# A change to a kernel

A Trainium2 kernel in Tile. Each change is traced through the code before it is run; then its result is given, and at the end why.

## The inputs

From the reference program:

~~~python
D_MODEL = 1024
BATCH = 1
SEQ = 256
DEPTH = 2
EPS = 1e-6
MLA_HEADS = 8
MLA_Q_LORA = 256
MLA_KV_LORA = 128
MLA_NOPE = 128
MLA_ROPE = 64
MLA_V = 128
MLA_QK = MLA_NOPE + MLA_ROPE
MLA_IN = MLA_Q_LORA + MLA_KV_LORA + MLA_ROPE
ROPE_THETA = 10000.0
Q_BLOCK = 128
MLSTM_HEADS = 8
MLSTM_V = D_MODEL // MLSTM_HEADS
MLSTM_QK = MLSTM_V // 2
MLSTM_QK_TOT = MLSTM_HEADS * MLSTM_QK
MLSTM_V_TOT = MLSTM_HEADS * MLSTM_V
MLSTM_IN = 2 * MLSTM_QK_TOT + MLSTM_V_TOT + D_MODEL + 2 * MLSTM_HEADS
MLSTM_CHUNK = 64
CONV_W = 4
GATE_CAP = 15.0
D_FF = 7 * D_MODEL // 2
N_EXPERTS = 8
TOP_K = 2
N_EVEN = (DEPTH + 1) // 2
N_ODD = DEPTH // 2
kernel_name = 'hybrid_mla_mlstm_moe_trunk'
~~~

The reference program's inputs, by name, type and shape:

~~~text
x: float32 [1, 256, 1024]
positions: int32 [1, 256]
norm_mix: float32 [2, 1024]
norm_ffn: float32 [2, 1024]
final_norm: float32 [1024]
mla_w_in: float32 [1, 1024, 448]
mla_q_norm: float32 [1, 256]
mla_w_qb: float32 [1, 256, 1536]
mla_kv_norm: float32 [1, 128]
mla_w_kvb: float32 [1, 128, 2048]
mla_w_out: float32 [1, 1024, 1024]
mlstm_w_in: float32 [1, 1024, 3088]
mlstm_conv_w: float32 [1, 4, 1024]
mlstm_conv_b: float32 [1, 1024]
mlstm_gate_b: float32 [1, 16]
mlstm_head_norm: float32 [1, 1024]
mlstm_w_out: float32 [1, 1024, 1024]
ffn_w_gate: float32 [1, 1024, 3584]
ffn_w_up: float32 [1, 1024, 3584]
ffn_w_down: float32 [1, 3584, 1024]
moe_router: float32 [1, 1024, 8]
moe_w_gate: float32 [1, 8, 1024, 3584]
moe_w_up: float32 [1, 8, 1024, 3584]
moe_w_down: float32 [1, 8, 3584, 1024]
~~~

## The kernel

This version passes the check below. Parts that the changes do not touch are left out, as marked.

~~~python
from contextlib import ExitStack
from functools import partial
import numpy as np
import concourse.bass as bass
import concourse.tile as tile
from concourse import mybir
from concourse.masks import make_identity
from concourse._compat import with_exitstack
F32 = mybir.dt.float32
F32R = mybir.dt.float32r
BF16 = mybir.dt.bfloat16
I32 = mybir.dt.int32
AF = mybir.ActivationFunctionType
OP = mybir.AluOpType
AX = mybir.AxisListType
P = 128
S = 256
NT = S // P
D = 1024
KB = D // P
EPS = 1e-6
HEADS = 8
Q_LORA, KV_LORA, NOPE, ROPE, VD = 256, 128, 128, 64, 128
QK = NOPE + ROPE
MLA_IN = Q_LORA + KV_LORA + ROPE
DFF = 3584
NCH = DFF // 512
NE = 8
MASKED = -1e30
SHIFT = 1000.0
TWO_PI = 6.283185307179586
NB_RAW = 9
NB_HI = 4
NB_LO = 4
AHEAD = 3
WARM1 = 0
PER = 1
POOL = 0
WARM2 = 2
FIRST = 2
SECOND = 3
T_LAG = 2
START0 = 5
START1 = 1
START2 = 6
START3 = 2
START4 = 4
EARLY = (4, 0, 0), (4, 0, 1), (0, 0, 0), (0, 0, 1)
def _parts_of_two_pi():
    parts, rest = [], TWO_PI
    for bits in (8, 8, 8):
        m, e = np.frexp(rest)
        piece = float(np.ldexp(np.floor(m * 2**bits), e - bits))
        parts.append(piece)
        rest -= piece
    parts.append(float(np.float32(rest)))
    return parts
@with_exitstack
def trunk(ctx: ExitStack, tc: tile.TileContext, out, rope_inv, x, positions, norm_mix, norm_ffn,
# ... lines 60 to 63 left out
    one = ctx.enter_context(tc.tile_pool(name="one", bufs=1))
    weights = ctx.enter_context(tc.tile_pool(name="weights", bufs=1))
    big = ctx.enter_context(tc.tile_pool(name="big", bufs=1))
    work = ctx.enter_context(tc.tile_pool(name="work", bufs=2))
    psum = ctx.enter_context(tc.tile_pool(name="psum", bufs=1, space=bass.MemoryType.PSUM))
    count = [0]
    def uniq(name):
        count[0] += 1
        return f"{name}_{count[0]}"
    def const(shape, dtype, name):
        return one.tile(shape, dtype, name=name, tag=name)
    def bigt(shape, dtype, name):
        return big.tile(shape, dtype, name=uniq(name), tag="big", bufs=6)
    SHARED = {"lat": "hid", "qr": "act", "rope_u": "ye_hi", "rope_v": "ye_lo", "pr": "act", "pT": "hid",
              "conv": "hid", "qks": "act", "y": "hid",
              "pack0": "hT_hi", "pack1": "hT_lo", "pack2": "ye_hi", "pos_i": "oh", "pos_f": "oh", "ang": "ohT", "turns": "ohT",
              "rows": "hT_hi", "rb": "oh", "g_rows": "oh", "nM": "ye_hi", "gr": "ohT", "Mr": "ohT"}
    def tmp(shape, dtype, name):
        tag = SHARED.get(name, name)
        return work.tile(shape, dtype, name=uniq(name), tag=tag, bufs={"act": 3, "junk": 1}.get(tag, 2))
    def ps(tag, shape, dtype=F32):
        return psum.tile(shape, dtype, name=uniq("ps_" + tag), tag=tag, bufs=4)
    def load(src, shape, key=None):
        if key in early:
            return early.pop(key)
        n = int(np.prod(shape[1:]))
        t = weights.tile([P, 2048], F32, name=uniq("raw"), tag="raw", bufs=NB_RAW)
        v = t[:, :n]
        if len(shape) == 3:
            v = v.rearrange("p (k c) -> p k c", k=shape[1])
        nc.sync.dma_start(v, src)
        return v
    early = {}
    held = []
    chores = []
    def load_early(src, key):
        early[key] = bigt([P] + list(src.shape[1:]), F32, "early")
        nc.gpsimd.dma_start(early[key], src)
    class Stream:
        def __init__(self):
            self.items, self.ready, self.later, self.at = [], [], [], 0
        def piece(self, src, shape, use, after=None, key=None):
            raw = []
            def get(j):
                if not raw:
                    raw.append(load(src, shape, key))
                v = raw[0]
                return split(v[:, 2 * j:2 * j + 2] if shape[1] == 4 else v[:, j])
            self.items.append((lambda: get(0), lambda w: use(0, w), None))
            self.items.append((lambda: get(1), lambda w: use(1, w), after))
        def fill(self, upto):
            while len(self.ready) < upto and self.at + len(self.ready) < len(self.items):
                self.ready.append(self.items[self.at + len(self.ready)][0]())
        def soon(self, n, f):
            self.later.append([n, f])
# ... lines 119 to 131 left out
    def split(v, sub=nc.vector):
        shape = list(v.shape)
        n = int(np.prod(shape[1:]))
        hi = weights.tile([P, 1024], F32R, name=uniq("whi"), tag="whi", bufs=NB_HI)[:, :n]
        lo = weights.tile([P, 1024], F32R, name=uniq("wlo"), tag="wlo", bufs=NB_LO)[:, :n]
        if len(shape) == 3:
            hi = hi.rearrange("p (k c) -> p k c", k=shape[1])
            lo = lo.rearrange("p (k c) -> p k c", k=shape[1])
        for _ in range(PER):
            if chores:
                chores.pop(0)()
        with ExitStack() as order:
            if held:
                for ins in held.pop(0):
                    order.enter_context(tc.issue_after(ins))
            nc.scalar.copy(hi, v)
            if sub:
                sub.tensor_sub(lo, v, hi.bitcast(F32))
        return hi, lo
    def mm3(o, l, r, start, stop):
        nc.tensor.matmul(o, l[0], r[0], start=start, stop=False)
        nc.tensor.matmul(o, l[0], r[1], start=False, stop=False)
        nc.tensor.matmul(o, l[1], r[0], start=False, stop=stop)
    def cols(w):
        return w.rearrange("(k p) c -> p k c", p=P)
    ident = const([P, P], F32, "ident")
    make_identity(nc, ident)
    xs = const([P, NT, D], F32, "xs")
# ... lines 160 to 162 left out
    PACKS = [("pack0", [(norm_mix[0:1].rearrange("l (b p) -> (l b) p", p=P), 8)]),
# ... lines 164 to 169 left out
    NCOL = 83
    COL_MIX0, COL_Q, COL_KV, COL_FFN, COL_MIX1, COL_CW, COL_CB, COL_HN = 0, 8, 10, 11, 27, 35, 67, 75
    packs = []
    def load_pack(i, queue):
        name, parts = PACKS[i]
        n = sum(rows for _, rows in parts)
        pack = tmp([n, P], F32, name)
        at_row = 0
        for src, rows in parts:
            queue.dma_start(pack[at_row:at_row + rows], src)
            at_row += rows
        packs.append((pack, n))
    load_pack(0, nc.scalar)
    pos_i = tmp([NT, P], I32, "pos_i")
    nc.gpsimd.dma_start(pos_i, positions.rearrange("o (b p) -> (o b) p", p=P))
    inv = const([P, ROPE // 2], F32, "inv")
    nc.scalar.dma_start(inv, rope_inv.to_broadcast([P, ROPE // 2]))
    raw_in = [load(cols(mla_w_in[0])[:, 4 * i:4 * i + 4], [P, 4, MLA_IN]) for i in range(2)]
    load_pack(1, nc.sync)
    raw_qb = [load(cols(mla_w_qb[0])[:, k], [P, HEADS * QK]) for k in range(2)]
    raw_kvb = load(mla_w_kvb[0], [P, HEADS * (NOPE + VD)])
    load_pack(2, nc.sync)
    gate_b = const([P, 2 * HEADS], F32, "gate_b")
    nc.gpsimd.dma_start(gate_b, mlstm_gate_b.to_broadcast([P, 2 * HEADS]))
    raw_g = const([P, KB, 2 * HEADS], F32, "raw_g")
    nc.sync.dma_start(raw_g, cols(mlstm_w_in[0])[:, :, 3072:3088])
    filler = const([P, 512], BF16, "filler")
    nc.vector.memset(filler, 1.0)
    def keep_warm(n):
        p = ps("b", [P, 512])
        for _ in range(n):
            nc.tensor.matmul(p, filler[:, :P], filler, start=True, stop=True)
    keep_warm(START0)
    identb = const([P, P], BF16, "identb")
    nc.gpsimd.tensor_copy(identb, ident)
    maskq = const([P, 3, P], BF16, "maskq")
    masks = const([P, 3, P], BF16, "masks")
    for m, sign in ((maskq, 1), (masks, -1)):
        nc.gpsimd.memset(m, 0.0)
        for b in (0, 2):
            nc.gpsimd.affine_select(out=m[:, b], in_=m[:, b], compare_op=OP.is_ge, fill=MASKED, base=0,
                                    pattern=[[-sign, P]], channel_multiplier=sign)
    upto = const([P, P], F32, "upto")
    nc.gpsimd.memset(upto, 1.0)
    nc.gpsimd.affine_select(out=upto, in_=upto, compare_op=OP.is_ge, fill=0.0, base=0,
                            pattern=[[1, P]], channel_multiplier=-1)
    ones = const([P, P], F32, "ones")
    nc.gpsimd.memset(ones, 1.0)
    beforeb = const([P, P], BF16, "beforeb")
    nc.gpsimd.memset(beforeb, 1.0)
    nc.gpsimd.affine_select(out=beforeb, in_=beforeb, compare_op=OP.is_gt, fill=0.0, base=0,
                            pattern=[[1, P]], channel_multiplier=-1)
    onesb = const([P, P], BF16, "onesb")
    nc.gpsimd.memset(onesb, 1.0)
    slots = const([P, S], F32, "slots")
    nc.gpsimd.iota(slots, pattern=[[1, S]], base=-int(SHIFT), channel_multiplier=0,
                   allow_small_or_imprecise_dtypes=True)
    earlier = const([P, NE, NE], F32, "earlier")
    nc.gpsimd.memset(earlier, 1.0)
    nc.gpsimd.affine_select(out=earlier, in_=earlier, compare_op=OP.is_gt, fill=0.0, base=0,
                            pattern=[[1, NE], [-1, NE]], channel_multiplier=0)
    R = 32 + HEADS
    gg = const([P, NT, R], F32, "gg")
# ... lines 233 to 238 left out
    def to_columns(i, c0):
        pack, n = packs[i]
        p = ps("b", [P, n])
        nc.tensor.transpose(p, pack, ident[:n, :n])
        nc.vector.tensor_copy(col[:, c0:c0 + n], p)
    def gain(i):
        return col[:, i:i + 1]
# ... lines 246 to 269 left out
    def rsqrt(ssq, scales, name):
        y, steps = rsqrt_steps(ssq, scales, name)
        for step in steps:
            step()
        return y
    def square_sum(src, acc):
        junk = tmp([P, 1024], BF16, "junk")[:, :int(np.prod(src.shape[1:]))]
        nc.scalar.activation(junk, src, AF.Square, accum_out=acc)
    class Turned:
        def __init__(self, gain0):
            self.gain0, self.p = gain0, {}
        def turn(self, b, h):
            for k in range(4 * h, 4 * h + 4):
                if b == 0 and k % 2 == 0:
                    self.p[k // 2] = ps("a", [P, 2, S])
                nc.tensor.transpose(self.p[k // 2][:, k % 2, b * P:(b + 1) * P], xs[:, b, k * P:(k + 1) * P], ident)
        def parts(self, h):
            if h == 0:
                self.pair = bigt([P, KB, S], F32R, "xT_hi"), bigt([P, KB, S], F32R, "xT_lo")
            for k in (4 * h, 4 * h + 2, 4 * h + 1, 4 * h + 3):
                last = gain_split(self.pair[0][:, k:k + 1], self.pair[1][:, k:k + 1], self.p[k // 2][:, k % 2:k % 2 + 1],
                           self.gain0 + k)
            held[:] = [[(), last], [(), held[-1] if held else (), last, last]][h]
        def done(self, b, h):
            if h == 1:
                for bb in range(NT):
                    self.turn(bb, b)
                self.parts(b)
            if (b, h) == (1, 1):
                self.ssq = tmp([P, NT], F32, "turned_s")
                for bb in range(NT):
                    square_sum(xs[:, bb], self.ssq[:, bb:bb + 1])
        def rsqrt(self, name):
            return rsqrt(self.ssq, [(0, NT, D)], name)
    def gain_split(hi, lo, t, i):
        n = t.shape[1]
        for j in range(n):
            first = nc.scalar.activation(hi[:, j], t[:, j], AF.Copy, scale=gain(i + j))
            second = nc.vector.scalar_tensor_tensor(lo[:, j], t[:, j], gain(i + j), hi[:, j].bitcast(F32),
                                                    op0=OP.mult, op1=OP.subtract)
        return first.ins, second.ins
    def tok(pair, k, b):
        return pair[0][:, k, b * P:(b + 1) * P], pair[1][:, k, b * P:(b + 1) * P]
    def at(pair, *idx):
        return pair[0][idx], pair[1][idx]
    def add_to_x(p, b, h):
        nc.vector.tensor_add(xs[:, b, h * 512:(h + 1) * 512], p, xs[:, b, h * 512:(h + 1) * 512])
    def in_order():
        return tc.manual_schedule(engines={nc.tensor.engine, nc.vector.engine, nc.scalar.engine})
    class Out:
        def __init__(self, w, done=None):
            self.w, self.done = w, done
            self.acc = {(b, h): ps("b", [P, 512]) for b in range(NT) for h in range(2)}
        def rows(self, i, pair, then=None):
            raw = load(cols(self.w)[:, 2 * i:2 * i + 2], [P, 2, D])
            wps = [split(raw[:, kk]) for kk in range(2)]
            if then:
                then()
            final = i == KB // 2 - 1
            order = [(kk, h, b) for kk in range(2) for h in range(2) for b in range(NT)]
            if final:
                order.sort(key=lambda o: o[1:])
            for kk, h, b in order:
                mm3(self.acc[b, h], tok(pair, kk, b), at(wps[kk], slice(None), slice(h * 512, h * 512 + 512)),
                    i + kk == 0, final and kk == 1)
                if final and kk == 1:
                    add_to_x(self.acc[b, h], b, h)
                    if self.done:
                        self.done(b, h)
    def rope_steps(dst, src, cb, sb, n, on=nc.vector):
        H = ROPE // 2
        cb = cb[:, None, :].to_broadcast([P, n, H])
        sb = sb[:, None, :].to_broadcast([P, n, H])
        steps = []
        for half, cu, cv, op in ((slice(0, H), cb, sb, on.tensor_sub), (slice(H, ROPE), sb, cb, on.tensor_add)):
            u = tmp([P, HEADS, H], F32, "rope_u")[:, :n]
            v = tmp([P, HEADS, H], F32, "rope_v")[:, :n]
            steps += [partial(on.tensor_mul, u, src[:, :, :H], cu),
                      partial(on.tensor_mul, v, src[:, :, H:], cv),
                      partial(op, dst[:, :, half], u, v)]
        return steps
    def rope(*args):
        for f in rope_steps(*args):
            f()
# ... lines 354 to 356 left out
    pos_f = tmp([NT, P], F32, "pos_f")
# ... lines 358 to 370 left out
    ang = tmp([P, NT, ROPE // 2], F32, "ang")
    turns = tmp([P, NT, ROPE // 2], F32, "turns")
# ... lines 373 to 378 left out
    for part in _parts_of_two_pi():
# ... lines 380 to 382 left out
    rx, more = rsqrt_steps(ssq, [(0, NT, D)], "mix0")
    steps += more
    def step(n=1):
        for _ in range(min(n, len(steps))):
            steps.pop(0)()
    aT = bigt([P, KB, S], F32R, "xT_hi"), bigt([P, KB, S], F32R, "xT_lo")
    def x_block(k):
        gain_split(aT[0][:, k:k + 1], aT[1][:, k:k + 1], x_p[k // 2][:, k % 2:k % 2 + 1], COL_MIX0 + k)
        step(2)
# ... lines 392 to 394 left out
    def in_split(i, sub=nc.vector):
        w = split(raw_in[i // 2][:, 2 * (i % 2):2 * (i % 2) + 2], sub)
        step(2)
        return w
    def in_products(i, w, b):
        for l, r in ((0, 0), (1, 0), (0, 1)):
            for kk in range(2):
                k = 2 * i + kk
                nc.tensor.matmul(proj[b][:, :MLA_IN], aT[l][:, k, b * P:(b + 1) * P], w[r][:, kk],
                                 start=k + l + r == 0, stop=k == KB - 1 and r == 1)
    def q_split(k, half, sub=nc.vector):
        return split(raw_qb[k][:, half * 4 * QK:(half + 1) * 4 * QK], sub)
    QSUB = nc.gpsimd, nc.gpsimd
# ... lines 408 to 420 left out
    nc.scalar.activation(cos, turns, AF.Sin, scale=-1.0, bias=half_pi)
# ... lines 422 to 430 left out
    def lat_squares(b):
        square_sum(proj[b][:, :Q_LORA], ssq[:, b:b + 1])
        square_sum(proj[b][:, Q_LORA:Q_LORA + KV_LORA], ssq[:, NT + b:NT + b + 1])
# ... lines 434 to 454 left out
    scale = QK ** -0.5
    cq = const([P, NT, 2, ROPE // 2], F32, "cq")
# ... lines 457 to 462 left out
    def lat_block(k):
        gain_split(cT_hi[:, k:k + 1], cT_lo[:, k:k + 1], lat_p[k % 2][:, k // 2:k // 2 + 1], COL_Q + k)
# ... lines 465 to 471 left out
    def q_rotary(wq4, b):
        p = ps("a", [P, 4, ROPE])
        for k in range(2):
            mm3(p, tok(cT, k, b), at(wq4[k], slice(None), slice(None), slice(NOPE, QK)), k == 0, k == 1)
        return p
    def by_head(wq):
        return [tuple(w.rearrange("p (h c) -> p h c", h=4) for w in wk) for wk in wq]
    qr_first = [q_rotary(by_head(wq_first), b) for b in range(NT)]
    rows = tmp([P, 2, S], F32, "rows")
# ... lines 481 to 494 left out
    def rotary_key():
        kr_p = ps("b", [P, S])
        for b in range(NT):
            kr = tmp([P, 2, ROPE], F32, "kr")
            cx = tmp([P, 2, ROPE // 2], F32, "cx")
            for i, table in enumerate((cos, sin)):
                nc.vector.tensor_scalar(cx[:, i], table[:, b], rx[:, b:b + 1], None, op0=OP.mult)
            rope(kr, lats[b][:, 384:].rearrange("p (n c) -> p n c", n=2), cx[:, 0], cx[:, 1], 2)
            nc.tensor.transpose(kr_p[:, b * P:(b + 1) * P], kr, ident)
        nc.scalar.copy(krT[:ROPE, 0], kr_p[:ROPE])
        nc.scalar.copy(krT[ROPE:, 1], kr_p[ROPE:])
    vt = bigt([P, NT, D], F32, "vt")
    probs, outs = [], []
    def attend(h, pr, q, k):
# ... lines 509 to 523 left out
        for b in range(NT):
            blk = slice(b, 2 * b + 1)
            nc.vector.tensor_scalar(pr[:, blk], pr[:, blk], sm[:, b:b + 1], None, op0=OP.mult)
    def heads_out(h2):
        o = ps("a", [P, 2, S])
        for j in range(2):
# ... lines 530 to 537 left out
        hi = tmp([P, 2, S], F32R, "hT_hi")
        lo = tmp([P, 2, S], F32R, "hT_lo")
# ... lines 540 to 586 left out
    out_mla = Out(mla_w_out[0], x_ffn.done)
    for h2 in range(HEADS // 2):
        if h2 >= 2:
            outs.append(heads_out(h2))
        if h2:
            out_mla.rows(h2 - 1, outs[h2 - 1])
    with in_order():
        out_mla.rows(HEADS // 2 - 1, outs[-1])
    def ffn_gains():
        gains = []
        for h in range(2):
            gains.append(tmp([P, 512], F32, ("ye_hi", "ye_lo")[h]))
            nc.gpsimd.dma_start(gains[h], norm_ffn[1:2, h * 512:(h + 1) * 512].to_broadcast([P, 512]))
        return gains
    def router_pair(g):
        t = bigt([P, 2, D], F32, "wr")
        nc.gpsimd.dma_start(t, router_rows[None, 2 * g:2 * g + 2].to_broadcast([P, 2, D]))
        return t
    def times_ffn_gain(t, gains):
        for h in range(2):
            part = slice(h * 512, (h + 1) * 512)
            nc.gpsimd.tensor_mul(t[:, :, part], t[:, :, part], gains[h][:, None, :].to_broadcast([P, 2, 512]))
    def dot(acc, a, b):
        junk = tmp([P, 1024], BF16, "junk")
        nc.vector.tensor_tensor_reduce(junk, a, b, 1.0, 0.0, OP.mult, OP.add, acc)
    wr = [router_pair(g) for g in range(NE // 2)]
    gains = ffn_gains()
    for t in wr:
        times_ffn_gain(t, gains)
    wo_wr = const([P, KB, NE], F32, "wo_wr")
    x_wr = const([P, NT, NE], F32, "x_wr")
    w_out_piece = {}
    def out_dot(k, e):
        if k % 2 == 0 and e == 0:
            w_out_piece[0] = load(cols(mlstm_w_out[0])[:, k:k + 2], [P, 2, D])
        dot(wo_wr[:, k, e:e + 1], w_out_piece[0][:, k % 2], wr[e // 2][:, e % 2])
    chores += [partial(out_dot, k, e) for k in range(KB) for e in range(NE)]
    class Chunk:
        def __init__(self, aT, r, nb, wg, wu, wd, c, down, before):
            self.nb, self.wd, self.c, self.down = nb, wd, c, down
            self.hid = []
            act = []
            for which, w in enumerate((wg, wu)):
                p = [ps("a", [P, 512]) for _ in range(nb)]
                for i in range(2):
                    raw = load(cols(w)[:, 4 * i:4 * i + 4, c * 512:(c + 1) * 512], [P, 4, 512])
                    for k2 in range(2):
                        wp = split(raw[:, 2 * k2:2 * k2 + 2])
                        for b in range(nb):
                            for kk in range(2):
                                k = 4 * i + 2 * k2 + kk
                                mm3(p[b], tok(aT, k, b), at(wp, slice(None), kk), k == 0, k == KB - 1)
                for b in range(nb):
                    if which == 0:
                        a = tmp([P, 512], F32, "act")
                        nc.scalar.activation(a, p[b], AF.Silu, scale=r[:, b:b + 1])
                        act.append(a)
                    else:
                        hid = tmp([P, 512], F32, "hid")
                        nc.vector.scalar_tensor_tensor(hid, p[b], r[:, b:b + 1], act[b], op0=OP.mult, op1=OP.mult)
                        self.hid.append(hid)
                if which == 0 and before:
                    before.transposed()
        def transposed(self, tags=("hT_hi", "hT_lo")):
            self.parts = parts = []
            for b in range(self.nb):
                t = ps("a", [P, 4, P])
                for j in range(4):
                    nc.tensor.transpose(t[:, j], self.hid[b][:, j * P:(j + 1) * P], ident)
                hi = tmp([P, 4, P], F32R, tags[0])
                lo = tmp([P, 4, P], F32R, tags[1])
                nc.scalar.copy(hi, t)
                nc.vector.tensor_sub(lo, t, hi.bitcast(F32))
                parts.append((hi, lo))
        def finish(self, i):
            k = 4 * self.c + 2 * i
            raw = load(cols(self.wd)[:, k:k + 2], [P, 2, D])
            self.down(self.c, i, self.parts, [split(raw[:, kk]) for kk in range(2)])
# ... lines 665 to 667 left out
    x_mix = Turned(COL_MIX1)
    def dense_down(c, i, parts, wps):
        final = c == NCH - 1 and i == 1
        order = [(kk, h, b) for kk in range(2) for h in range(2) for b in range(NT)]
        if final:
            order.sort(key=lambda o: o[1:])
        for kk, h, b in order:
# ... lines 675 to 682 left out
    last = None
    for c in range(NCH):
        ch = Chunk(aT, r, NT, ffn_w_gate[0], ffn_w_up[0], ffn_w_down[0], c, dense_down, last)
        if last:
# ... lines 687 to 689 left out
            last.finish(1)
        last = ch
    last.finish(0)
    with in_order():
        last.finish(1)
    while chores:
        chores.pop(0)()
    aT = x_mix.pair
    w1 = mlstm_w_in[0]
    wg = weights.tile([P, KB, 2, 2 * HEADS], F32R, name=uniq("whi"), tag="whi", bufs=NB_HI)
    nc.scalar.copy(wg[:, :, 0], raw_g)
    nc.vector.tensor_sub(wg[:, :, 1], raw_g, wg[:, :, 0].bitcast(F32))
    qk = bigt([P, KB, S], F32, "qk")
    def by_channel(piece):
        p2 = [ps("a", [P, 2, S]) for _ in range(2)]
        for i in range(2):
            raw = load(cols(w1)[:, 4 * i:4 * i + 4, piece * 512:(piece + 1) * 512], [P, 4, 512])
            for k2 in range(2):
                wp = split(raw[:, 2 * k2:2 * k2 + 2])
                for j in range(4):
                    for kk in range(2):
                        k = 4 * i + 2 * k2 + kk
                        mm3(p2[j // 2][:, j % 2], at(wp, slice(None), kk, slice(j * P, (j + 1) * P)),
                            at(aT, slice(None), k), k == 0 and j % 2 == 0, k == KB - 1 and j % 2 == 1)
        return p2
    def convolved(c, p):
        src = tmp([P, S], F32, "qks")
        nc.vector.tensor_mul(src, p, rb)
        cv = tmp([P, S], F32, "conv")
        nc.scalar.activation(cv, src, AF.Identity, scale=gain(COL_CW + 3 * 8 + c), bias=gain(COL_CB + c))
        on = nc.vector
        for d in range(1, 4):
            on.scalar_tensor_tensor(cv[:, d:], src[:, :S - d], gain(COL_CW + (3 - d) * 8 + c), cv[:, d:],
                                    op0=OP.mult, op1=OP.add)
        nc.scalar.activation(qk[:, c], cv, AF.Silu)
    def x_dot(b, e):
        dot(x_wr[:, b, e:e + 1], xs[:, b], wr[e // 2][:, e % 2])
    gains = ffn_gains()
    def again(g):
        wr[g] = router_pair(g)
        times_ffn_gain(wr[g], gains)
    chores += [partial(x_dot, b, e) for e in range(4) for b in range(NT)]
    chores[4:4] = [partial(again, 2)]
    chores += [partial(again, 3)]
    chores += [partial(x_dot, b, e) for e in range(4, 8) for b in range(NT)]
    pq = by_channel(0)
    rx = x_mix.rsqrt("mix1")
    rb_p = ps("b", [P, S])
    for b in range(NT):
        nc.tensor.matmul(rb_p[:, b * P:(b + 1) * P], rx[:, b:b + 1].to_broadcast([P, P]), ident, start=True, stop=True)
    rb = tmp([P, S], F32, "rb")
    nc.scalar.copy(rb, rb_p)
    G = 2 * HEADS
    rows_p = ps("b", [2 * G, S])
# ... lines 744 to 747 left out
    g_rows = tmp([2 * G, S], F32, "g_rows")
# ... lines 749 to 757 left out
    nc.scalar.activation(gl, gl, AF.Tanh, scale=1.0 / 15.0)
# ... lines 759 to 773 left out
    gr = tmp([R, S], F32, "gr")
    nc.vector.tensor_copy(gr, gp)
    Mr = tmp([R, S], F32, "Mr")
    nc.vector.tensor_tensor_scan(Mr, gr, gr, 0.0, op0=OP.max, op1=OP.max)
    nM = tmp([R, 3, P], F32R, "nM")
# ... lines 779 to 791 left out
    pq = by_channel(1)
    def by_token(c0):
        pv = [ps("a", [P, 512]) for _ in range(NT)]
        for i in range(2):
            raw = load(cols(w1)[:, 4 * i:4 * i + 4, c0:c0 + 512], [P, 4, 512])
            for k2 in range(2):
                wp = split(raw[:, 2 * k2:2 * k2 + 2])
                for b in range(NT):
                    for kk in range(2):
                        k = 4 * i + 2 * k2 + kk
                        mm3(pv[b], tok(aT, k, b), at(wp, slice(None), kk), k == 0, k == KB - 1)
        return pv
    while chores:
        chores.pop(0)()
    wo_pair = const([P, KB, 2, NE], F32R, "wo_pair")
    nc.scalar.copy(wo_pair[:, :, 0], wo_wr)
    nc.vector.tensor_sub(wo_pair[:, :, 1], wo_wr, wo_pair[:, :, 0].bitcast(F32))
    vx = bigt([P, NT, HEADS, VD + 1], F32, "vx")
    nc.gpsimd.memset(vx[:, :, :, VD:], 1.0)
    for piece in range(2):
        pv = by_token(1024 + piece * 512)
        if piece == 0:
            for c in range(4):
                convolved(4 + c, pq[c // 2][:, c % 2])
        else:
            nc.scalar.activation(floor, floor, AF.Exp)
        for b in range(NT):
            nc.scalar.activation(vx[:, b, 4 * piece:4 * piece + 4, :VD], pv[b].rearrange("p (h c) -> p h c", h=4),
                                 AF.Copy, scale=rx[:, b:b + 1])
    wts = [bigt([P, 4, 3, P], F32, "wts") for _ in range(2)]
    for h in range(HEADS):
        e = ps("b", [P, 3, P])
        ef = e.rearrange("p a c -> p (a c)")
        nc.tensor.matmul(ef, identb, masks.rearrange("p a c -> p (a c)"), start=True, stop=False)
        nc.tensor.matmul(ef, pick[:, h:h + 1].to_broadcast([R, P]), nM.rearrange("p a c -> p (a c)"),
                         start=False, stop=True)
        ex = tmp([P, 3, P], F32, "pr")
        nc.scalar.activation(ex[:, 0:2], e[:, 0:2], AF.Exp, bias=gg[:, 0, h:h + 1])
        nc.scalar.activation(ex[:, 2], e[:, 2], AF.Exp, bias=gg[:, 1, h:h + 1])
        s = ps("b", [P, 3, P])
        part = slice((h % 2) * 64, (h % 2) * 64 + 64)
# ... lines 833 to 839 left out
    for h in range(HEADS):
# ... lines 841 to 850 left out
        hm.append(wt[:, 0:2])
        nc.vector.tensor_copy(hm[h], n[:, :, :VD])
    nc.vector.reciprocal(den, den)
    nc.vector.tensor_mul(hsq, hsq, den)
    nc.vector.tensor_mul(hsq, hsq, den)
    r = rsqrt(hsq, [(0, NT * HEADS, VD)], "head")
    nc.vector.tensor_mul(r, r, den)
    og = bigt([P, NT, D], F32, "og")
    for piece in range(2):
        pv = by_token(2048 + piece * 512)
        for b in range(NT):
            nc.scalar.activation(og[:, b, piece * 512:(piece + 1) * 512], pv[b], AF.Sigmoid, scale=rx[:, b:b + 1])
    for e, c, i in EARLY[:3]:
        load_early(cols(moe_w_down[0, e])[:, 4 * c + 2 * i:4 * c + 2 * i + 2], (e, c, i))
    x_gain = bigt([P, NT, D], F32, "x_gain")
    ssq_h = const([P, 2, NT], F32, "ssq_h")
    lg = const([P, NT, NE], F32, "lg")
    gt = const([P, NT, NE, NE], F32, "gt")
    eq = const([P, NT, NE, NE], F32, "eq")
    rank = const([P, NT, NE], F32, "rank")
    sel = const([P, NT, NE], BF16, "sel")
    slot = const([P, NT, NE], F32, "slot")
    gains = ffn_gains()
    def times_gain(b, h):
        part = slice(h * 512, (h + 1) * 512)
        nc.vector.tensor_mul(x_gain[:, b, part], xs[:, b, part], gains[h])
    def square(b, h):
        square_sum(xs[:, b, h * 512:(h + 1) * 512], ssq_h[:, h, b:b + 1])
    def compare():
        full = [P, NE, NE]
        for b in range(NT):
            other = lg[:, b][:, None, :].to_broadcast(full)
            mine = lg[:, b][:, :, None].to_broadcast(full)
            nc.vector.tensor_tensor(gt[:, b], other, mine, op=OP.is_gt)
            nc.vector.tensor_tensor(eq[:, b], other, mine, op=OP.is_equal)
            nc.vector.tensor_mul(eq[:, b], eq[:, b], earlier)
        nc.vector.tensor_add(gt, gt, eq)
        nc.vector.tensor_reduce(rank, gt, axis=AX.X, op=OP.add)
        nc.vector.tensor_scalar(sel, rank, 2.0, None, op0=OP.is_lt)
    l_rows = ps("a", [2 * NE, S])
    def logit_rows(i, pair):
        for j in range(2):
            k = 2 * i + j
            for n in range(2):
                nc.tensor.matmul(l_rows, wo_pair[:, k].rearrange("p a e -> p (a e)"), pair[n][:, j],
                                 start=k + n == 0, stop=k == KB - 1 and n == 1)
    def logit_copy():
        l_sb.append(tmp([2 * NE, S], F32, "g_rows"))
        nc.scalar.copy(l_sb[0], l_rows)
    l_sb, l_p, pp = [], [], []
    def logits():
        l_p.append(ps("a", [P, NT, 2, NE]))
        for b in range(NT):
            nc.tensor.transpose(l_p[0][:, b].rearrange("p a c -> p (a c)"), l_sb[0][:, b * P:(b + 1) * P],
                                ident[:2 * NE, :2 * NE])
        nc.vector.tensor_add(lg, x_wr, l_p[0][:, :, 0])
        nc.vector.tensor_add(lg, lg, l_p[0][:, :, 1])
        compare()
    def places():
        pp.append(ps("a", [P, 3, NE]))
        p = pp[0]
        nc.tensor.matmul(p[:, 0], beforeb, sel[:, 0], start=True, stop=True)
        nc.tensor.matmul(p[:, 1], onesb, sel[:, 0], start=True, stop=False)
        nc.tensor.matmul(p[:, 1], beforeb, sel[:, 1], start=False, stop=True)
        nc.tensor.matmul(p[:, 2], onesb, sel[:, 0], start=True, stop=False)
        nc.tensor.matmul(p[:, 2], onesb, sel[:, 1], start=False, stop=True)
        nc.vector.scalar_tensor_tensor(slot, sel, -SHIFT, p[:, 0:2], op0=OP.mult, op1=OP.add)
        ohs.append(one_hot(0, 0))
    ohs = []
    def one_hot(e, base):
        oh = tmp([P, NT, P], F32, "oh")
        for b in range(NT):
            nc.vector.tensor_scalar(oh[:, b], slots[:, base:base + P], slot[:, b, e:e + 1], None, op0=OP.is_equal)
        return oh
    def to_experts(b, h):
        times_gain(b, h)
        square(b, h)
        (logits, places, None, None)[2 * h + b] and (logits, places, None, None)[2 * h + b]()
    out_mlstm = Out(mlstm_w_out[0], to_experts)
    before = None
    for h2 in range(HEADS // 2):
        t = ps("a", [P, 2, S])
        y = tmp([P, 2, NT, VD], F32, "y")
        for j in range(2):
            h = 2 * h2 + j
            for b in range(NT):
                nc.vector.scalar_tensor_tensor(y[:, j, b], hm[h][:, b], r[:, 2 * h + b:2 * h + b + 1],
                                               og[:, b, h * VD:(h + 1) * VD], op0=OP.mult, op1=OP.mult)
                nc.tensor.transpose(t[:, j, b * P:(b + 1) * P], y[:, j, b], ident)
        hi = tmp([P, 2, S], F32R, "hT_hi")
        lo = tmp([P, 2, S], F32R, "hT_lo")
        gain_split(hi, lo, t, COL_HN + 2 * h2)
        if before:
            out_mlstm.rows(h2 - 1, before)
        before = hi, lo
        logit_rows(h2, before)
    tokens, act, hid, hT, acc, frow = {}, {}, {}, {}, {}, []
    def expert_chunk(e, c):
        chunk = slice(c * 512, (c + 1) * 512)
        for w, after in ((moe_w_gate, gated), (moe_w_up, upped)):
            p = []
            for i in range(2):
                moe.piece(cols(w[0, e])[:, 4 * i:4 * i + 4, chunk], [P, 4, 512], partial(inner, e, i, p),
                          partial(after, e, c, p) if i else None)
    def inner(e, i, p, j, w):
        if i + j == 0:
            p.append(ps("a", [P, 512]))
        xg = tokens[e][0]
        for kk in range(2):
            k = 4 * i + 2 * j + kk
            mm3(p[0], (xg[:, 0, k], xg[:, 1, k]), at(w, slice(None), kk), k == 0, k == KB - 1)
    def gated(e, c, p):
        act[e, c] = tmp([P, 512], F32, "act")
        nc.scalar.activation(act[e, c], p[0], AF.Silu, scale=tokens[e][2])
        if c == 3 and e + 1 < NE:
            oh = one_hot(e + 1, 0)
            pair = bigt([P, 2, KB, P], F32R, "xg")
            for k4 in range(2):
                moe.soon(2 + 2 * k4, partial(gather, oh, pair, k4))
            moe.soon(6, lambda: tokens.update({e + 1: (pair, by_slot(oh, F32R), scales(oh))}))
        elif c == 3:
            frow.append(bigt([P, D], F32, "frow"))
            nc.gpsimd.dma_start(frow[0], final_norm[None, :].to_broadcast([P, D]))
# ... lines 974 to 976 left out
        def transposed():
            t = ps("a", [P, 4, P])
            for j in range(4):
                nc.tensor.transpose(t[:, j], h[:, j * P:(j + 1) * P], ident)
            hi = tmp([P, 4, P], F32R, "hT_hi")
            lo = tmp([P, 4, P], F32R, "hT_lo")
            nc.scalar.copy(hi, t)
            nc.vector.tensor_sub(lo, t, hi.bitcast(F32))
            hT[e, c] = hi, lo
        moe.soon(T_LAG, transposed)
    def expert_down(e, c):
        for i in range(2):
            moe.piece(cols(moe_w_down[0, e])[:, 4 * c + 2 * i:4 * c + 2 * i + 2], [P, 2, D], partial(outer, e, c, i),
                      partial(summed, e) if i and c == NCH - 1 else None, (e, c, i))
    def outer(e, c, i, j, w):
        k = 2 * i + j
        for h in range(2):
            if c + k == 0:
                acc[h] = ps("b", [P, 512])
            mm3(acc[h], at(hT[e, c], slice(None), k), at(w, slice(None), slice(h * 512, h * 512 + 512)),
                c + k == 0, c == NCH - 1 and k == 3)
# ... lines 998 to 1013 left out
    def scatter(e, h, b, ye):
        ohT = tokens[e][1]
        p = ps("b", [P, 512])
        for n, part in enumerate(ye):
            nc.tensor.matmul(p, ohT[:, b * P:(b + 1) * P], part, start=n == 0, stop=n == 1)
        xo = xs[:, b, h * 512:(h + 1) * 512]
        nc.vector.scalar_tensor_tensor(xo, p, cw[:, b, e:e + 1], xo, op0=OP.mult, op1=OP.add)
    moe = Stream()
    for e in range(NE):
        for c in range(NCH):
            expert_chunk(e, c)
            if e + c:
                expert_down(*((e, c - 1) if c else (e - 1, NCH - 1)))
    expert_down(NE - 1, NCH - 1)
    for e, c, i in EARLY[3:]:
        load_early(cols(moe_w_down[0, e])[:, 4 * c + 2 * i:4 * c + 2 * i + 2], (e, c, i))
    region = ExitStack()
    region.enter_context(in_order())
    logit_copy()
    out_mlstm.rows(HEADS // 2 - 1, before, partial(moe.fill, FIRST))
    is1 = const([P, NT, NE], F32, "is1")
    is2 = const([P, NT, NE], F32, "is2")
    top = const([P, 2, NT], F32, "top")
    tt = const([P, NT, NE], F32, "tt")
    cw = const([P, NT, NE], F32, "cw")
    most = const([P, 1], F32, "most")
    over = const([1, 1], I32, "over")
    def two_best():
        nc.vector.tensor_scalar(is2, rank, 1.0, None, op0=OP.is_equal)
        nc.vector.tensor_reduce(top[:, 0], lg, axis=AX.X, op=OP.max)
        nc.vector.tensor_mul(tt, lg, is2)
        nc.vector.tensor_reduce(most, pp[0][:, 2], axis=AX.X, op=OP.max)
        nc.vector.tensor_reduce(top[:, 1], tt, axis=AX.X, op=OP.add)
    def their_weights():
        nc.vector.tensor_sub(top[:, 1], top[:, 1], top[:, 0])
        nc.vector.tensor_scalar(is1, rank, 0.0, None, op0=OP.is_equal)
        nc.vector.tensor_scalar(over, most[0:1], float(P), None, op0=OP.is_gt)
        nc.vector.tensor_mul(top[:, 1], top[:, 1], r)
        nc.scalar.activation(top[:, 0], top[:, 1], AF.Sigmoid, scale=-1.0)
        nc.scalar.activation(top[:, 1], top[:, 1], AF.Sigmoid)
    def combine_weights():
        for b in range(NT):
            nc.vector.tensor_scalar(cw[:, b], is1[:, b], top[:, 0, b:b + 1], None, op0=OP.mult)
        for b in range(NT):
            nc.vector.scalar_tensor_tensor(cw[:, b], is2[:, b], top[:, 1, b:b + 1], cw[:, b], op0=OP.mult, op1=OP.add)
    def by_slot(oh, dtype):
        ohT = tmp([P, S], dtype, "ohT")
        t = ps("a", [P, S])
        for b in range(NT):
            nc.tensor.transpose(t[:, b * P:(b + 1) * P], oh[:, b], ident)
        nc.scalar.copy(ohT, t)
        return ohT
    def scales(oh):
        p = ps("a", [P, 1])
        for b in range(NT):
            nc.tensor.matmul(p, oh[:, b], r[:, b:b + 1], start=b == 0, stop=b == NT - 1)
        scale = tmp([P, 1], F32, "scale")
        nc.vector.tensor_copy(scale, p)
        return scale
    def gathered(oh, k4):
        t = ps("a", [P, 4, P])
        for b in range(NT):
            for j in range(4):
                k = 4 * k4 + j
                nc.tensor.matmul(t[:, j], x_gain[:, b, k * P:(k + 1) * P], oh[:, b],
                                 start=b + j == 0, stop=b == NT - 1 and j == 3)
        return t
    def gather(oh, pair, k4):
        t = gathered(oh, k4)
        hi, lo = pair[:, 0, 4 * k4:4 * k4 + 4], pair[:, 1, 4 * k4:4 * k4 + 4]
        nc.scalar.copy(hi, t)
        nc.vector.tensor_sub(lo, t, hi.bitcast(F32))
    oh = ohs[0]
# ... lines 1087 to 1090 left out
    pair = bigt([P, 2, KB, P], F32R, "xg")
# ... lines 1092 to 1146 left out
        for h, part in enumerate(halves):
# ... lines 1148 to 1154 left out
        for part in halves:
            nc.sync.dma_start(ov[:, b, part], xg[:, b, part])
_INS = ["x", "positions", "norm_mix", "norm_ffn", "final_norm", "mla_w_in", "mla_q_norm", "mla_w_qb",
# ... lines 1158 to 1160 left out
def kernel(**inputs):
# ... lines 1162 to 1167 left out
    args = {"rope_inv": nc.dram_tensor("rope_inv_dram", inv.shape, F32, kind="ExternalInput").ap()}
    for name in _INS:
        a = np.ascontiguousarray(inputs[name])
        arrays[f"{name}_dram"] = a
        args[name] = nc.dram_tensor(f"{name}_dram", a.shape, mybir.dt.from_np(a.dtype), kind="ExternalInput").ap()
    rows = np.ascontiguousarray(np.swapaxes(inputs["moe_router"][0], 0, 1))
    arrays["router_rows_dram"] = rows
    args["router_rows"] = nc.dram_tensor("router_rows_dram", rows.shape, F32, kind="ExternalInput").ap()
    args["out"] = nc.dram_tensor("out_dram", (1, S, D), F32, kind="ExternalOutput").ap()
# ... lines 1177 to 1181 left out
~~~

## The check

Each version is built for the chip and then run in the instruction-level simulator with its race detector on. The run must end, and the outputs must be finite and agree with the reference within bounds. A version can fail by a data race, a semaphore race, a deadlock, NaN or inf, wrong values, a read of memory that it has not written, or a refusal by the build. The simulator fills memory that was never written with NaN and refuses most reads of bytes that still belong to an earlier tile. Tile gives a tile its slot at its first write; tiles of one tag take their slots in the order in which the code first writes them, while other ready work may be reordered; a deadlock over slots is found when the kernel is built.

## Change 1, to the kernel above

~~~diff
--- before.py
+++ after.py
@@ -29,12 +29,15 @@
 MASKED = -1e30
 SHIFT = 1000.0
 TWO_PI = 6.283185307179586
-NB_RAW = 9
+NB_RAW = 10
 NB_HI = 4
 NB_LO = 4
 AHEAD = 3
 WARM1 = 0
 PER = 1
+AT0 = 4
+AT1 = 6
+AT2 = 4
 POOL = 0
 WARM2 = 2
 FIRST = 2
@@ -45,7 +48,7 @@
 START2 = 6
 START3 = 2
 START4 = 4
-EARLY = (4, 0, 0), (4, 0, 1), (0, 0, 0), (0, 0, 1)
+EARLY = (4, 0, 0), (4, 0, 1), (0, 1, 1), (6, 0, 0)
 def _parts_of_two_pi():
     parts, rest = [], TWO_PI
     for bits in (8, 8, 8):
@@ -76,11 +79,11 @@
         return big.tile(shape, dtype, name=uniq(name), tag="big", bufs=6)
     SHARED = {"lat": "hid", "qr": "act", "rope_u": "ye_hi", "rope_v": "ye_lo", "pr": "act", "pT": "hid",
               "conv": "hid", "qks": "act", "y": "hid",
-              "pack0": "hT_hi", "pack1": "hT_lo", "pack2": "ye_hi", "pos_i": "oh", "pos_f": "oh", "ang": "ohT", "turns": "ohT",
-              "rows": "hT_hi", "rb": "oh", "g_rows": "oh", "nM": "ye_hi", "gr": "ohT", "Mr": "ohT"}
+              "pack0": "hT_hi", "pack1": "hT_lo", "pack2": "ye_hi", "pos_i": "oh", "pos_f": "slots", "ang": "ohT", "turns": "ohT",
+              "gt": "oh", "eq": "ohT", "raw_g": "ohT", "rg": "ohT", "kr": "ohT", "cx": "oh", "rows": "hT_hi", "rb": "slots", "g_rows": "oh", "nM": "ye_hi", "gr": "ohT", "Mr": "ohT"}
     def tmp(shape, dtype, name):
         tag = SHARED.get(name, name)
-        return work.tile(shape, dtype, name=uniq(name), tag=tag, bufs={"act": 3, "junk": 1}.get(tag, 2))
+        return work.tile(shape, dtype, name=uniq(name), tag=tag, bufs={"junk": 1, "oh": 1, "slots": 1}.get(tag, 2))
     def ps(tag, shape, dtype=F32):
         return psum.tile(shape, dtype, name=uniq("ps_" + tag), tag=tag, bufs=4)
     def load(src, shape, key=None):
@@ -191,14 +194,12 @@
     load_pack(2, nc.sync)
     gate_b = const([P, 2 * HEADS], F32, "gate_b")
     nc.gpsimd.dma_start(gate_b, mlstm_gate_b.to_broadcast([P, 2 * HEADS]))
-    raw_g = const([P, KB, 2 * HEADS], F32, "raw_g")
-    nc.sync.dma_start(raw_g, cols(mlstm_w_in[0])[:, :, 3072:3088])
-    filler = const([P, 512], BF16, "filler")
-    nc.vector.memset(filler, 1.0)
+    onesb = const([P, P], BF16, "onesb")
+    nc.vector.memset(onesb, 1.0)
     def keep_warm(n):
         p = ps("b", [P, 512])
         for _ in range(n):
-            nc.tensor.matmul(p, filler[:, :P], filler, start=True, stop=True)
+            nc.tensor.matmul(p, onesb, onesb[:, None, :].to_broadcast([P, 4, P]), start=True, stop=True)
     keep_warm(START0)
     identb = const([P, P], BF16, "identb")
     nc.gpsimd.tensor_copy(identb, ident)
@@ -219,11 +220,6 @@
     nc.gpsimd.memset(beforeb, 1.0)
     nc.gpsimd.affine_select(out=beforeb, in_=beforeb, compare_op=OP.is_gt, fill=0.0, base=0,
                             pattern=[[1, P]], channel_multiplier=-1)
-    onesb = const([P, P], BF16, "onesb")
-    nc.gpsimd.memset(onesb, 1.0)
-    slots = const([P, S], F32, "slots")
-    nc.gpsimd.iota(slots, pattern=[[1, S]], base=-int(SHIFT), channel_multiplier=0,
-                   allow_small_or_imprecise_dtypes=True)
     earlier = const([P, NE, NE], F32, "earlier")
     nc.gpsimd.memset(earlier, 1.0)
     nc.gpsimd.affine_select(out=earlier, in_=earlier, compare_op=OP.is_gt, fill=0.0, base=0,
@@ -320,16 +316,18 @@
         def __init__(self, w, done=None):
             self.w, self.done = w, done
             self.acc = {(b, h): ps("b", [P, 512]) for b in range(NT) for h in range(2)}
-        def rows(self, i, pair, then=None):
+        def weights(self, i):
             raw = load(cols(self.w)[:, 2 * i:2 * i + 2], [P, 2, D])
-            wps = [split(raw[:, kk]) for kk in range(2)]
-            if then:
-                then()
+            return [split(raw[:, kk]) for kk in range(2)]
+        def rows(self, i, pair, wps=None, between={}):
+            wps = wps or self.weights(i)
             final = i == KB // 2 - 1
             order = [(kk, h, b) for kk in range(2) for h in range(2) for b in range(NT)]
             if final:
                 order.sort(key=lambda o: o[1:])
-            for kk, h, b in order:
+            for n, (kk, h, b) in enumerate(order):
+                if n in between:
+                    between[n]()
                 mm3(self.acc[b, h], tok(pair, kk, b), at(wps[kk], slice(None), slice(h * 512, h * 512 + 512)),
                     i + kk == 0, final and kk == 1)
                 if final and kk == 1:
@@ -592,34 +590,34 @@
             out_mla.rows(h2 - 1, outs[h2 - 1])
     with in_order():
         out_mla.rows(HEADS // 2 - 1, outs[-1])
-    def ffn_gains():
-        gains = []
-        for h in range(2):
-            gains.append(tmp([P, 512], F32, ("ye_hi", "ye_lo")[h]))
-            nc.gpsimd.dma_start(gains[h], norm_ffn[1:2, h * 512:(h + 1) * 512].to_broadcast([P, 512]))
-        return gains
+    rows_at = ctx.enter_context(tc.tile_pool(name="rows_at", bufs=1, space=bass.MemoryType.DRAM))
+    gain_router = rows_at.tile([NE, D], F32, name="gain_router")
+    rg = tmp([NE * KB, 2, P], F32, "rg")
+    nc.gpsimd.dma_start(rg[:, 0], router_rows.rearrange("e (k q) -> (e k) q", q=P))
+    for e in range(NE):
+        nc.gpsimd.dma_start(rg[e * KB:(e + 1) * KB, 1], norm_ffn[1].rearrange("(k q) -> k q", q=P))
+    nc.gpsimd.tensor_mul(rg[:, 0], rg[:, 0], rg[:, 1])
+    nc.gpsimd.dma_start(gain_router.rearrange("e (k q) -> (e k) q", q=P), rg[:, 0])
     def router_pair(g):
-        t = bigt([P, 2, D], F32, "wr")
-        nc.gpsimd.dma_start(t, router_rows[None, 2 * g:2 * g + 2].to_broadcast([P, 2, D]))
-        return t
-    def times_ffn_gain(t, gains):
-        for h in range(2):
-            part = slice(h * 512, (h + 1) * 512)
-            nc.gpsimd.tensor_mul(t[:, :, part], t[:, :, part], gains[h][:, None, :].to_broadcast([P, 2, 512]))
+        return gain_router[None, 2 * g:2 * g + 2].to_broadcast([P, 2, D])
     def dot(acc, a, b):
         junk = tmp([P, 1024], BF16, "junk")
         nc.vector.tensor_tensor_reduce(junk, a, b, 1.0, 0.0, OP.mult, OP.add, acc)
-    wr = [router_pair(g) for g in range(NE // 2)]
-    gains = ffn_gains()
-    for t in wr:
-        times_ffn_gain(t, gains)
-    wo_wr = const([P, KB, NE], F32, "wo_wr")
+    wr = []
+    for g in range(NE // 2):
+        wr.append(bigt([P, 2, D], F32, "wr"))
+        nc.gpsimd.dma_start(wr[g], router_pair(g))
+    wo_wr = one.tile([P, KB, NE], F32, name="wo_wr", tag="maskq")
     x_wr = const([P, NT, NE], F32, "x_wr")
-    w_out_piece = {}
+    piece = []
     def out_dot(k, e):
         if k % 2 == 0 and e == 0:
-            w_out_piece[0] = load(cols(mlstm_w_out[0])[:, k:k + 2], [P, 2, D])
-        dot(wo_wr[:, k, e:e + 1], w_out_piece[0][:, k % 2], wr[e // 2][:, e % 2])
+            piece[:] = [load(cols(mlstm_w_out[0])[:, k:k + 2], [P, 2, D])]
+        dot(wo_wr[:, k, e:e + 1], piece[0][:, k % 2], wr[e // 2][:, e % 2])
+    def x_dot(b, e):
+        if e % 2 == 0 and b == 0:
+            piece[:] = [load(router_pair(e // 2), [P, 2, D])]
+        dot(x_wr[:, b, e:e + 1], xs[:, b], piece[0][:, e % 2])
     chores += [partial(out_dot, k, e) for k in range(KB) for e in range(NE)]
     class Chunk:
         def __init__(self, aT, r, nb, wg, wu, wd, c, down, before):
@@ -696,6 +694,8 @@
         chores.pop(0)()
     aT = x_mix.pair
     w1 = mlstm_w_in[0]
+    raw_g = tmp([P, KB, 2 * HEADS], F32, "raw_g")
+    nc.gpsimd.dma_start(raw_g, cols(w1)[:, :, 3072:3088])
     wg = weights.tile([P, KB, 2, 2 * HEADS], F32R, name=uniq("whi"), tag="whi", bufs=NB_HI)
     nc.scalar.copy(wg[:, :, 0], raw_g)
     nc.vector.tensor_sub(wg[:, :, 1], raw_g, wg[:, :, 0].bitcast(F32))
@@ -722,16 +722,6 @@
             on.scalar_tensor_tensor(cv[:, d:], src[:, :S - d], gain(COL_CW + (3 - d) * 8 + c), cv[:, d:],
                                     op0=OP.mult, op1=OP.add)
         nc.scalar.activation(qk[:, c], cv, AF.Silu)
-    def x_dot(b, e):
-        dot(x_wr[:, b, e:e + 1], xs[:, b], wr[e // 2][:, e % 2])
-    gains = ffn_gains()
-    def again(g):
-        wr[g] = router_pair(g)
-        times_ffn_gain(wr[g], gains)
-    chores += [partial(x_dot, b, e) for e in range(4) for b in range(NT)]
-    chores[4:4] = [partial(again, 2)]
-    chores += [partial(again, 3)]
-    chores += [partial(x_dot, b, e) for e in range(4, 8) for b in range(NT)]
     pq = by_channel(0)
     rx = x_mix.rsqrt("mix1")
     rb_p = ps("b", [P, S])
@@ -801,22 +791,21 @@
                         k = 4 * i + 2 * k2 + kk
                         mm3(pv[b], tok(aT, k, b), at(wp, slice(None), kk), k == 0, k == KB - 1)
         return pv
-    while chores:
-        chores.pop(0)()
-    wo_pair = const([P, KB, 2, NE], F32R, "wo_pair")
+    wo_pair = one.tile([P, KB, 2, NE], F32R, name="wo_pair", tag="cq")
     nc.scalar.copy(wo_pair[:, :, 0], wo_wr)
     nc.vector.tensor_sub(wo_pair[:, :, 1], wo_wr, wo_pair[:, :, 0].bitcast(F32))
     vx = bigt([P, NT, HEADS, VD + 1], F32, "vx")
     nc.gpsimd.memset(vx[:, :, :, VD:], 1.0)
-    for piece in range(2):
-        pv = by_token(1024 + piece * 512)
-        if piece == 0:
+    for piece_of_v in range(2):
+        pv = by_token(1024 + piece_of_v * 512)
+        if piece_of_v == 0:
             for c in range(4):
                 convolved(4 + c, pq[c // 2][:, c % 2])
+            chores += [partial(x_dot, b, e) for e in range(NE) for b in range(NT)]
         else:
             nc.scalar.activation(floor, floor, AF.Exp)
         for b in range(NT):
-            nc.scalar.activation(vx[:, b, 4 * piece:4 * piece + 4, :VD], pv[b].rearrange("p (h c) -> p h c", h=4),
+            nc.scalar.activation(vx[:, b, 4 * piece_of_v:4 * piece_of_v + 4, :VD], pv[b].rearrange("p (h c) -> p h c", h=4),
                                  AF.Copy, scale=rx[:, b:b + 1])
     wts = [bigt([P, 4, 3, P], F32, "wts") for _ in range(2)]
     for h in range(HEADS):
@@ -856,21 +845,27 @@
     r = rsqrt(hsq, [(0, NT * HEADS, VD)], "head")
     nc.vector.tensor_mul(r, r, den)
     og = bigt([P, NT, D], F32, "og")
-    for piece in range(2):
-        pv = by_token(2048 + piece * 512)
-        for b in range(NT):
-            nc.scalar.activation(og[:, b, piece * 512:(piece + 1) * 512], pv[b], AF.Sigmoid, scale=rx[:, b:b + 1])
+    for h in range(2):
+        pv = by_token(2048 + h * 512)
+        for b in range(NT):
+            nc.scalar.activation(og[:, b, h * 512:(h + 1) * 512], pv[b], AF.Sigmoid, scale=rx[:, b:b + 1])
     for e, c, i in EARLY[:3]:
         load_early(cols(moe_w_down[0, e])[:, 4 * c + 2 * i:4 * c + 2 * i + 2], (e, c, i))
     x_gain = bigt([P, NT, D], F32, "x_gain")
     ssq_h = const([P, 2, NT], F32, "ssq_h")
     lg = const([P, NT, NE], F32, "lg")
-    gt = const([P, NT, NE, NE], F32, "gt")
-    eq = const([P, NT, NE, NE], F32, "eq")
+    gt = tmp([P, NT, NE, NE], F32, "gt")
+    eq = tmp([P, NT, NE, NE], F32, "eq")
     rank = const([P, NT, NE], F32, "rank")
     sel = const([P, NT, NE], BF16, "sel")
     slot = const([P, NT, NE], F32, "slot")
-    gains = ffn_gains()
+    slots = tmp([P, S], F32, "slots")
+    nc.gpsimd.iota(slots, pattern=[[1, S]], base=-int(SHIFT), channel_multiplier=0,
+                   allow_small_or_imprecise_dtypes=True)
+    gains = []
+    for h in range(2):
+        gains.append(tmp([P, 512], F32, ("ye_hi", "ye_lo")[h]))
+        nc.gpsimd.dma_start(gains[h], norm_ffn[1:2, h * 512:(h + 1) * 512].to_broadcast([P, 512]))
     def times_gain(b, h):
         part = slice(h * 512, (h + 1) * 512)
         nc.vector.tensor_mul(x_gain[:, b, part], xs[:, b, part], gains[h])
@@ -894,8 +889,9 @@
             for n in range(2):
                 nc.tensor.matmul(l_rows, wo_pair[:, k].rearrange("p a e -> p (a e)"), pair[n][:, j],
                                  start=k + n == 0, stop=k == KB - 1 and n == 1)
-    def logit_copy():
-        l_sb.append(tmp([2 * NE, S], F32, "g_rows"))
+        if i < HEADS // 2 - 1:
+            return
+        l_sb.append(tmp([2 * NE, S], F32, "act"))
         nc.scalar.copy(l_sb[0], l_rows)
     l_sb, l_p, pp = [], [], []
     def logits():
@@ -925,9 +921,8 @@
     def to_experts(b, h):
         times_gain(b, h)
         square(b, h)
-        (logits, places, None, None)[2 * h + b] and (logits, places, None, None)[2 * h + b]()
     out_mlstm = Out(mlstm_w_out[0], to_experts)
-    before = None
+    ys = []
     for h2 in range(HEADS // 2):
         t = ps("a", [P, 2, S])
         y = tmp([P, 2, NT, VD], F32, "y")
@@ -940,10 +935,11 @@
         hi = tmp([P, 2, S], F32R, "hT_hi")
         lo = tmp([P, 2, S], F32R, "hT_lo")
         gain_split(hi, lo, t, COL_HN + 2 * h2)
-        if before:
-            out_mlstm.rows(h2 - 1, before)
-        before = hi, lo
-        logit_rows(h2, before)
+        ys.append((hi, lo))
+        if h2 < HEADS // 2 - 1:
+            logit_rows(h2, ys[h2])
+        if 0 < h2 < HEADS // 2 - 1:
+            out_mlstm.rows(h2 - 1, ys[h2 - 1])
     tokens, act, hid, hT, acc, frow = {}, {}, {}, {}, {}, []
     def expert_chunk(e, c):
         chunk = slice(c * 512, (c + 1) * 512)
@@ -1029,8 +1025,11 @@
         load_early(cols(moe_w_down[0, e])[:, 4 * c + 2 * i:4 * c + 2 * i + 2], (e, c, i))
     region = ExitStack()
     region.enter_context(in_order())
-    logit_copy()
-    out_mlstm.rows(HEADS // 2 - 1, before, partial(moe.fill, FIRST))
+    nearly = out_mlstm.weights(HEADS // 2 - 2)
+    last = out_mlstm.weights(HEADS // 2 - 1)
+    out_mlstm.rows(HEADS // 2 - 2, ys[-2], nearly, {AT0: partial(logit_rows, HEADS // 2 - 1, ys[-1]), AT1: logits})
+    moe.fill(FIRST)
+    out_mlstm.rows(HEADS // 2 - 1, ys[-1], last, {AT2: places})
     is1 = const([P, NT, NE], F32, "is1")
     is2 = const([P, NT, NE], F32, "is2")
     top = const([P, 2, NT], F32, "top")
~~~

### Trace

1. Hunks in order.
- Constants: `NB_RAW` 9→10, new `AT0/AT1/AT2` = 4/6/4, and two entries of `EARLY`.
- Tags: `pos_f`, `rb`, `slots` go to tag `slots`; `gt`, `cx` to `oh`; `eq`, `raw_g`, `rg`, `kr` to `ohT`. Depth of `oh` 2→1, of `act` 3→2.
- `filler` is replaced by `onesb`, and the constant `slots` is removed.
- `Out.weights` is split out; `rows` takes `wps` and `between`.
- The router gain moves into the DRAM tile `gain_router`; `wr` is loaded from it. `wo_wr` takes `maskq`'s tag, `wo_pair` takes `cq`'s.
- `x_dot` reads a raw piece, its chores start after V piece 0, and the later drain is gone.
- `l_sb` moves to `act`; rows 2, logits and places are interleaved in the ordered region.

2. Space. Per partition, raw adds 8192 B. Savings: `act` 2048, `filler` 1024, `raw_g` 512, one `oh` slot 1024, `gt` and `eq` 1024, `kr` 1024 and `cx` 512 (if double buffered), `wo_wr` 256, `wo_pair` 512: 7936 B. The moved `slots` costs 1024 and saves 1024. Net growth is about 256 B. Visible pools: raw 81920, whi/wlo 32768, big 6×8256 = 49536, main work tags about 30720, so 194944 B, plus constants with `xs` 8192 and others left out. The limit is near 208 KiB, and the total cannot be formed exactly. Growth is small; some doubt stays.

3. Router gain. `rg` is [64, 2, 128], and partition 8e+k holds router row e, block k. The loop writes `rg[e*KB:(e+1)*KB, 1]` for e=0 (0..7), e=4 (32..39), e=7 (56..63), so all 64 rows are written before the multiply. Both GpSimd inputs and the output are in SBUF. The store inverts the load's layout. Are the later DRAM reads ordered? The Trainium skill's DMA page says queue position does not order a dependent DMA; a completion wait does. `gain_router` is a tile of a DRAM pool, so its write and the reads by gpsimd and sync are tracked and get those waits. Closed by `rows_at.tile(...)`.

4. Is every `x_dot` issued before `logits` reads `x_wr`? There are 8×2 = 16 chores, added after `by_token(1024)`. Pops, one per `split`: `by_token(1536)` 4, the two output-gate calls 8, making 12; `rows(0)` at h2=1 gives 2, `rows(1)` at h2=2 gives 2. Total 16. The last pop precedes the region, where `nearly` and `last` are split with an empty list. First chore e=0,b=0 loads pair 0; the middle e=4,b=0 loads pair 2; the last e=7,b=1 uses pair 3. `xs` is updated by `add_to_x` only in rows 3, so the dots see the old residual, as required. The 64 `out_dot` chores are popped one per `split` in the dense part, and the loop that stays after it drains any that are left. Counts agree.

5. Does the name `piece` get rebound? The loops that used it become `piece_of_v` and `h`; `by_channel(piece)` is a parameter and `Stream.piece` a method. The method `Out.weights` does not shadow the pool inside `load` or `split`, because class scope is not searched from functions. Closed.

6. Tag `oh`, one slot. First writes run `pos_i`, `cx` (b=0, then 1), `g_rows`, `gt`, then one-hots. `gt` ends at `tensor_reduce(rank, gt...)` in `logits`, before `places` writes `oh`. For expert e+1, the one-hot at `gated(e, 3)` follows the gathers, `by_slot` and `scales` of expert e. Tag `slots`: `pos_f`, `rb`, then the iota; `rb`'s last reader is `convolved(7)`, coded before the iota. Tag `ohT` has two slots: `ang`/`turns`, `kr` twice, `rg`, `raw_g`, `gr`/`Mr`, `eq`, `ohT`; each earlier group's printed readers precede. `maskq` has no printed reader after attention, since the gates read `masks`; `cq` is filled in the query part, whose readers are partly left out.

7. Tag `act`, two slots. A dense chunk needs two, for b=0 and b=1, both read by `hid` before the next chunk writes. Convolutions and `ex` rotate. `l_sb` comes after `ex`. The attention use is the question: `qr` has this tag and `attend` is partly left out. If three had to live at once, the build would find a deadlock; the printed lines do not settle it.

8. Big slots, six. At the early loads: two `wts`, `og`, three early tiles is 6 once `vx` is released. The fourth early tile and `x_gain` come after the `y` loop, when `wts` and `og` retire. At expert 0: `x_gain`, (4,0,0), (4,0,1), (0,1,1), (6,0,0), pair 0 is 6. Pair 1 is written after `gated(0, 3)`; `expert_down(0, 1)` is queued after chunk 2, before chunk 3, so (0,1,1) is released. Then `x_gain`, three early tiles and two pairs is 6; pair 2 waits for pair 0, last used in chunk (0,6). No cycle. At expert 4 two more go, so `frow` has room.

9. The ordered region. `nearly` and `last` take four whi and four wlo slots. `moe.fill(2)` takes two more, freed by rows 2's matmuls, which precede on TensorE. Inside rows 2, n=4 issues `logit_rows(3)` and the ScalarE copy, queued after weight copies whose slots rows 1 frees; n=6 transposes `l_sb`, and VectorE compares. Nothing there waits on `fill`. Rows 3 is sorted by (h, b), so n=4 comes before h=1; `places` then has `sel`. `ys[2]` and `ys[3]` occupy the two hT slots; `ys[1]` was consumed by rows 1 before `ys[3]` is written.

10. PSUM. The four out accumulators hold tag `b`. On `a`, `l_rows` is opened at `logit_rows(0)` and keeps a slot until the copy; the `t` tiles rotate in the other three. `l_p` and `pp` follow as copies release banks. The start flag is `k + n == 0`, the stop at k=7, n=1; its bank holds no other group, so `first_mm` clears nobody else's bits, as the Trainium skill's PSUM page requires.

11. `keep_warm` multiplies `onesb[:, None, :].to_broadcast([P, 4, P])` into `p` of [P, 512]. The count is 4×128 = 512 and one bank. The ranks differ; whether the builder compares only counts is not printed. `onesb` is memset on VectorE first and its bytes stay 1.0 for `places`. Values are unharmed.

12. Weighing. No certain fault is found. Remaining doubts, in the order met: a build refusal over space or the warm-up's operand shape, a slot deadlock on `act` in hidden attention code, and less likely a hidden late reader of `cq`. The riskiest new access is `logits` reading `x_wr`, closed by `chores += [partial(x_dot, b, e) ...]` with exactly 16 splits behind it. The forecast is that the version passes.

Verdict before the run: it passes the check (chance of passing: 75 in 100).

### Result

The version passed the check.

## Why change 1 passed

A near version deadlocked:

~~~text
DeadlockException: Deadlock detected!
Tile whi_849_4029 (needed by I-4031, InstTensorCopy from kernel.py::150) is waiting for a slot of tag 'whi' of pool 'weights' (bufs=4); all of that tag's slots are held by whi_839_4009, whi_842_4015, whi_844_4019, whi_847_4025.
Tile raw_928_4418 (needed by I-4419, InstDMACopy from kernel.py::97) is waiting for a slot of tag 'raw' of pool 'weights' (bufs=10); all of that tag's slots are held by raw_846_4023, raw_863_4155, raw_876_4210, raw_881_4242, raw_888_4267, raw_893_4289, raw_900_4314, raw_908_4345, raw_915_4370, raw_920_4392.
If the tiles on a line above must be live at the same time, raise bufs= for their tag or give some of them another tag.
[cut]
~~~

From that version to this one:

~~~diff
--- before.py
+++ after.py
@@ -1028,6 +1028,6 @@
     nearly = out_mlstm.weights(HEADS // 2 - 2)
     last = out_mlstm.weights(HEADS // 2 - 1)
+    out_mlstm.rows(HEADS // 2 - 2, ys[-2], nearly, {AT0: partial(logit_rows, HEADS // 2 - 1, ys[-1]), AT1: logits})
     moe.fill(FIRST)
-    out_mlstm.rows(HEADS // 2 - 2, ys[-2], nearly, {AT0: partial(logit_rows, HEADS // 2 - 1, ys[-1]), AT1: logits})
     out_mlstm.rows(HEADS // 2 - 1, ys[-1], last, {AT2: places})
     is1 = const([P, NT, NE], F32, "is1")
~~~

The riskiest place is `moe.fill(FIRST)` in the `in_order()` region. `NB_HI` is 4, and `nearly` and `last` take all four `whi` slots; filling needs two more, which only the matmuls of `rows(HEADS // 2 - 2, ...)` free.

Tracing the `uniq` counter back through `weights`, `load` and `split` likely makes `whi_839` the second `nearly` tile, `whi_842` and `whi_844` the `last` pair, and `whi_847` and `whi_849` the two filled tiles. The first `nearly` tile was thus already released.

In the near version, `whi_849`'s ScalarE copy waits for `whi_839`. Its readers are the kk=1 products, n=4 to 7. At n=6 `logits` transposes `l_sb[0]`, whose `nc.scalar.copy(l_sb[0], l_rows)` was issued at n=4, behind the filled copies on ScalarE. TensorE cannot reach products n=6 and n=7, so the slot never frees: a cycle. The blocked `raw` line is likely a consequence.

In the passing version the fill follows all eight product groups, so the `l_sb` copy comes first. The deciding rule is that the region keeps code order on TensorE, VectorE and ScalarE (from `in_order`), plus the slot limit in the message.

On a chip. No chip run of this version is shown, and a pass in the simulator leaves that open.

The trace in hindsight. Step 9 decided it: it counted four held `whi` slots and two more for the fill, placed rows 2's matmuls first, and checked that "Nothing there waits on `fill`". It did not spell out the cycle of the other order, and step 12 ranked `x_wr` as riskier. The pass settles for the build and simulator the doubts on space (step 2), the `act` slots (step 7), the warm-up operand (step 11) and a late reader of `cq` (steps 6 and 12). Steps 6 and 7 rested partly on left-out lines.

To carry over. When a prefetch that needs occupied slots is moved inside an in-order region, check that every product that frees them, and every copy those products wait for, comes earlier on its own engine.
